# A change to a kernel

A Trainium2 kernel in raw Bass. Each change is traced through the code before it is run; then its result is given, and at the end why.

## The inputs

From the reference program:

~~~python
D_MODEL = 1024
BATCH = 1
SEQ = 256
DEPTH = 2
HEAD_DIM = 64
N_Q_HEADS = 8
N_KV_HEADS = 2
GQA_GROUP = N_Q_HEADS // N_KV_HEADS
WINDOW = 128
ROPE_THETA = 10000.0
RET_HEADS = 4
RET_QK_DIM = 128
RET_V_DIM = 2 * RET_QK_DIM
RET_CHUNK = 128
RET_THETA = 10000.0
D_FF = 4 * D_MODEL
EPS = 1e-6
ATT_Q = N_Q_HEADS * HEAD_DIM
ATT_KV = N_KV_HEADS * HEAD_DIM
RET_QK = RET_HEADS * RET_QK_DIM
RET_V = RET_HEADS * RET_V_DIM
SPLIT_SIZES = (ATT_Q, ATT_KV, ATT_KV, RET_QK, RET_QK, RET_V, RET_V, D_MODEL, D_MODEL)
W_IN = sum(SPLIT_SIZES)
SPLIT_POINTS = tuple(int(v) for v in np.cumsum(SPLIT_SIZES)[:-1])
ATT_WIDTH = D_MODEL // 2
HEAD_DIM_2 = 128
ATT_HEADS = ATT_WIDTH // HEAD_DIM_2
ROT_DIM = HEAD_DIM_2 // 4
ROPE_THETA_2 = 500000.0
MOBA_BLOCK = 256
MOBA_TOPK = 3
Q_CHUNK = 128
POOL_WIDTH = D_MODEL // 2
POOL_WINDOWS = (2, 4, 8, 16)
POOL_GROUPS = len(POOL_WINDOWS)
POOL_GROUP_W = POOL_WIDTH // POOL_GROUPS
EVEN_IN = 4 * ATT_WIDTH + 2 * POOL_WIDTH
S5_STATE = 64
def setup_inputs(seed=0):
    out = dict(first_inputs(seed))
    for name, value in second_inputs(seed + 1).items():
        if name != "x":
            out[name + "_2"] = value
    return out
def setup_inputs(seed=0):
    import zlib
    import numpy as np
    out = dict(_drawn_inputs(seed))
    spreads = {}
    factors = {'o_lam_re_2': 8.0,
     'o_b_re_2': 2.979,
     'o_b_im_2': 3.315,
     'o_c_re_2': 2.919,
     'o_c_im_2': 3.127,
     'o_glu_b_2': 8.0,
     'o_ln_b_2': 8.0}
    for name, (base, spread) in spreads.items():
        noise = np.random.default_rng([zlib.crc32(name.encode()), seed]).standard_normal(out[name].shape)
        drawn = base * np.exp(spread * noise) if base else spread * noise
        out[name] = jnp.asarray(drawn.astype(out[name].dtype))
    for name, factor in factors.items():
        out[name] = (out[name] * factor).astype(out[name].dtype)
    return out
~~~

## The kernel

This version passes the check below. Parts that the changes do not touch are left out, as marked.

~~~python
from contextlib import ExitStack
import concourse.bass as bass
import numpy as np
from concourse import mybir
F32 = mybir.dt.float32
F32R = mybir.dt.float32r
ALU = mybir.AluOpType
ACT = mybir.ActivationFunctionType
AX_X = mybir.AxisListType.X
P = 128
D = 1024
SEQ = 256
DEPTH = 2
T = SEQ // P
KD = D // P
COLS = 512
KP = 4
# ... lines 18 to 21 left out
Q_HEADS = 8
KV_HEADS = 2
PAIRS = Q_HEADS // 2
RET_HEADS = 4
RET_QK = 128
RET_V = 256
BLOCK = 32
BLOCKS = P // BLOCK
# ... lines 30 to 44 left out
TWO_PI = 6.2831850
# ... lines 46 to 58 stand in the diff
ARENA = 19968
# ... lines 60 to 68 stand in the diff
E_OUT_PIECE = E_PIECE + 12
# ... lines 70 to 91 left out
SPLIT_RING = 3
# ... lines 93 to 98 stand in the diff
    f = np.float32
# ... lines 100 to 104 left out
    half = HEAD // 2
# ... lines 106 to 117 left out
    before = np.where(part[None, :] > part[:, None], 0.0, NEG)
# ... lines 119 to 130 left out
    at, where = 0, {}
# ... lines 132 to 136 left out
def build_program(nc, ins, consts, where, out):
    ctx = ExitStack()
    with ctx:
        def sb(name, shape, dt=F32):
            return ctx.enter_context(nc.sbuf_tensor(name, shape, dt))
        def sem(name):
            return ctx.enter_context(nc.semaphore(name))
# ... lines 144 to 155 left out
        hT_hi, hT_lo = hT[:, :, 0, :], hT[:, :, 1, :]
        uT_at = nc.sbuf_base
        uT_hi = sb("uT_hi", [P, KD, SEQ], F32R)
        uT_lo = sb("uT_lo", [P, KD, SEQ], F32R)
# ... lines 160 to 174 left out
        arena_at = nc.sbuf_base
        arena = sb("arena", [P, STACK_AT + 4 * HALF * CONV_SPAN])
# ... lines 177 to 188 left out
        ret_ss = sb("ret_ss", [P, T, RET_HEADS])
        ret_ms = sb("ret_ms", [P, T, RET_HEADS])
        ret_rstd = sb("ret_rstd", [P, T, RET_HEADS])
# ... lines 192 to 218 left out
        def area(start, *shape):
            n = int(np.prod(shape))
            assert start + n <= ARENA, (start, shape)
            v = arena[:, start:start + n]
            if len(shape) == 2:
                return v.rearrange("p (a b) -> p a b", a=shape[0])
            if len(shape) == 3:
                return v.rearrange("p (a b c) -> p a b c", a=shape[0], b=shape[1])
            return v
        z_ret = area(0, T, 2 * RET_HEADS * RET_QK)
        z_att = area(2048, T, 768)
        z_rv = area(3584, T, D)
        z_rg = area(5632, T, D)
        z_ga = area(7680, T, D)
        z_gb = area(9728, T, D)
        aqT = area(11776, PAIRS, SEQ)
# ... lines 235 to 242 stand in the diff
        a_moved = area(15360, T * BLOCKS, A_SLOTS * BLOCK)
# ... lines 244 to 249 stand in the diff
        relu_buf = area(16384, 2, 512)
# ... lines 251 to 296 left out
        bank = ctx.enter_context(nc.psum_tensor("bank", [P, 8, 512], F32))
        OUT = [bank[:, 0, :], bank[:, 1, :]]
        YA_BANKS = [bank[:, i, :] for i in (2, 5)]
# ... lines 300 to 306 left out
        UP = [bank[:, i, :] for i in (0, 1, 6, 7)]
        UP_PAIR = [bank[:, 2 * i:2 * i + 2, :] for i in (0, 3)]
        ROWS_T = [bank[:, i, :] for i in (6, 7, 3, 4)]
        ACC = [[bank[:, 2, :], bank[:, 3, :]], [bank[:, 4, :], bank[:, 5, :]]]
# ... lines 311 to 332 left out
        out_free = [sem(f"out_free{i}") for i in range(2)]
# ... lines 334 to 348 left out
        turned_lo = sem("turned_lo")
# ... lines 350 to 356 left out
        aT_ready = sem("aT_ready")
        tanh_ready = sem("tanh_ready")
# ... lines 359 to 361 left out
        scores_read = sem("scores_read")
# ... lines 363 to 369 left out
        oT_hi = sem("oT_hi")
        oT_lo = sem("oT_lo")
        s_far_done = sem("s_far_done")
        s_far_ready = sem("s_far_ready")
        ret_done = sem("ret_done")
        ret_sq = sem("ret_sq")
# ... lines 376 to 381 stand in the diff
        up_hi = sem("up_hi")
# ... lines 383 to 460 left out
        def square_piece(w, c, half):
            return w.rearrange("(k p) n -> p k n", p=P)[:, half * KP:half * KP + KP, c * COLS:(c + 1) * COLS]
# ... lines 463 to 474 stand in the diff
            if n < O_OUT_USE:
                return GLU_PIECE + n - GLU_USE
            return O_OUT_PIECE + 2 * (n - O_OUT_USE) + 1
        def stat_count(n, t):
            if n in (2 * DEPTH + 2, 2 * DEPTH + 3):
# ... lines 480 to 486 stand in the diff
            else:
# ... lines 488 to 493 left out
        def rotate_pairs(eng, o, l, t, tmp, between=lambda part: None):
            for g in (RQ, RK):
                eng.wait_ge(out_free[t], l * USES + g + 1)
# ... lines 497 to 544 left out
        def _(sp):
# ... lines 546 to 567 left out
            def load(piece):
                if n[0] == 4:
                    small_inputs()
                    sp.dma_start(const[:, FIRST_TABLES:], consts[:, FIRST_TABLES:]).then_inc(const_landed, 16)
                p = n[0]
                if p == O_PIECE + 6:
                    sp.wait_ge(s5_turned, 4)
                elif RAW_SLOTS[p] in RAW_SLOTS[:p]:
                    piece_split(sp, raw_before(p))
                if p == 0:
                    for k in range(2):
                        sp.dma_start(raw[:, 0, k:k + 1, :], piece[:, k:k + 1, :]).then_inc(first_landed[k], 16)
                    sp.dma_start(raw[:, 0, KP // 2:KP, :], piece[:, KP // 2:KP, :]).then_inc(raw_landed[0], 16)
                    rows_of_x(1, x_landed)
                elif p == 1:
                    sp.dma_start(raw[:, 1, 0:KP // 2, :], piece[:, 0:KP // 2, :]).then_inc(second_landed, 16)
                    sp.dma_start(raw[:, 1, KP // 2:KP, :], piece[:, KP // 2:KP, :]).then_inc(raw_landed[1], 16)
                else:
                    sp.dma_start(raw_at(p)[:, :, 0:piece.shape[2]], piece).then_inc(raw_landed[RAW_SLOTS[p]], 16)
                n[0] += 1
            def store_rows(dst, src, done):
                sp.dma_start(dst, src).then_inc(done, 16)
            def fetch_blocks(dst, src, done):
                for b in range(BLOCKS):
                    at = slice(b * BLOCK, (b + 1) * BLOCK)
                    sp.dma_start(dst[at, :, :], src.rearrange("(u q) (b x) -> b q u x", q=BLOCK, b=BLOCKS)[b]).then_inc(done, 16)
            def blocks_moved(l, piece):
# ... lines 595 to 601 left out
                if piece == 14:
                    sp.wait_ge(rope_done[0], l + 1)
                    store_rows(a_bounce[0:P, :], a_rows[:, 0, :], a_stored[0])
                if piece == 15:
                    sp.wait_ge(rope_done[1], l + 1)
                    store_rows(a_bounce[P:2 * P, :], a_rows[:, 1, :], a_stored[1])
# ... lines 608 to 624 stand in the diff
                            sp.wait_ge(out_free[t], l * USES + USE_UP)
# ... lines 626 to 680 left out
        def _(pe):
# ... lines 682 to 686 left out
            def products(parts, start, stop, shared=False, rows_hi=None, rows_lo=None, amid=None):
                for i, (dst, a_hi, a_lo, b_hi, b_lo, rows_moving) in enumerate(parts):
                    first, last_one = start and i == 0, stop and i == len(parts) - 1
                    if rows_hi is not None:
                        rows_hi(i)
                    pe.matmul(dst, a_hi, b_hi, start=first, stop=False, skip_group_check=shared)
                    if rows_lo is None:
                        pe.matmul(dst, a_hi, b_lo, start=False, stop=False, skip_group_check=shared)
                        mm = pe.matmul(dst, a_lo, b_hi, start=False, stop=last_one, skip_group_check=shared)
                    elif rows_moving:
                        pe.matmul(dst, a_lo, b_hi, start=False, stop=False, skip_group_check=shared)
                    else:
                        pe.matmul(dst, a_hi, b_lo, start=False, stop=False, skip_group_check=shared)
                    if i == 1 and amid is not None:
                        amid()
                if rows_lo is not None:
                    for i, (dst, a_hi, a_lo, b_hi, b_lo, rows_moving) in enumerate(parts):
                        rows_lo(i)
                        last_one = stop and i == len(parts) - 1
                        if rows_moving:
                            mm = pe.matmul(dst, a_hi, b_lo, start=False, stop=last_one, skip_group_check=shared)
                        else:
                            mm = pe.matmul(dst, a_lo, b_hi, start=False, stop=last_one, skip_group_check=shared)
                return mm
# ... lines 711 to 725 left out
            def rows_turned(turn, k0):
                def wait(ready):
                    return lambda i: pe.wait_ge(ready, 4 * turn + (k0 + i) // 2 + 1) if i % 2 == 0 else None
                return {"rows_hi": wait(turned_hi), "rows_lo": wait(turned_lo)}
# ... lines 730 to 856 left out
            def turn_rows(src, ready, need, groups=((0,), (1,), (2, 3)), tiles=range(T)):
                for banks in groups:
                    for t in tiles:
                        for i in banks:
                            pe.wait_ge(ready(t), need(t, i))
                            for k in (2 * i, 2 * i + 1):
                                c = (k % 2) * SEQ + t * P
                                last = pe.transpose(ROWS_T[i][:, c:c + P], src[:, t, k * P:(k + 1) * P], ident)
                            if t == T - 1:
                                last.then_inc(turned, 1)
# ... lines 867 to 878 left out
            def window(l, g):
# ... lines 880 to 891 left out
                if g == 6:
                    pe.wait_ge(s_ret_ready, 2 * l + 1)
# ... lines 894 to 903 stand in the diff
                    for e, rows_e, kv in heads:
                        pe.matmul(bank[:, 6 + e, 0:P], aqT[rows_e, i, 0:P], akT[rows_e, kv, 0:P], start=True, stop=True)
                    for e, rows_e, kv in heads:
# ... lines 907 to 936 stand in the diff
                        for e in range(2):
                            kv = (2 * i + e) // (Q_HEADS // KV_HEADS)
                            v_at = slice(640 + kv * HEAD, 640 + (kv + 1) * HEAD)
# ... lines 940 to 955 stand in the diff
                s = [(p0 + i) % SPLIT_RING for i in range(2)]
# ... lines 957 to 963 stand in the diff
                    return pe.matmul(UP[j][:, 0:SEQ], w_lo[:, s[i], kk, at[j]], hT_hi[:, i * KP + kk, :], start=False,
                                     stop=(i == 1 and kk == KP - 1), skip_group_check=True)
                def upper_first():
                    parts = [(UP[0][:, 0:SEQ], w_hi[:, s[0], kk, at[0]], w_lo[:, s[0], kk, at[0]], hT_hi[:, kk, :], hT_lo[:, kk, :], True)
# ... lines 968 to 974 stand in the diff
# ... lines 975 to 1057 left out
            def mlp_down(l, f):
                pe.wait_ge(up_lo, 2 * (l * F_GROUPS + f + 1))
                for c in range(2):
# ... lines 1061 to 1063 left out
                    for t in range(T):
                        at = slice(t * P, (t + 1) * P)
                        k0 = (f % 2) * HALF
                        parts = [(ACC[t][c], uT_hi[:, k0 + j, at], uT_lo[:, k0 + j, at], w_hi[:, s, j, :], w_lo[:, s, j, :], False)
# ... lines 1068 to 1075 left out
            for l in range(DEPTH):
# ... lines 1077 to 1080 left out
                else:
                    turn_rows(x, lambda t: x_mlp, lambda t, i: 4 * (l - 1) + 2 * (i // 2) + t + 1)
                for g in range(W_IN_GROUPS):
                    if l == 0 and g == 1:
# ... lines 1085 to 1107 stand in the diff
                mlp_up(l, 1)
# ... lines 1109 to 1119 left out
            for i in range(4):
                for j in (2 * i, 2 * i + 1):
                    for t in range(T):
                        c = (j % 2) * SEQ + t * P
                        src = (zq, zk)[j // ATT2_HEADS][:, t, (j % ATT2_HEADS) * P:(j % ATT2_HEADS + 1) * P]
# ... lines 1125 to 1295 left out
        def _(act):
# ... lines 1297 to 1306 left out
            def step(p):
                split(p + AHEAD)
# ... lines 1309 to 1320 left out
            def turn_hi(ph, gain=None, scale=1.0, banks=range(4)):
                for i in banks:
                    act.wait_ge(turned, 4 * ph + i + 1)
                    if gain is None:
                        last = act.activation(hT_hi[:, 2 * i:2 * i + 2, :], ROWS_T[i].rearrange("p (k t) -> p k t", k=2), copy, scale=scale)
                    else:
                        for k in (2 * i, 2 * i + 1):
                            last = act.activation(hT_hi[:, k, :], ROWS_T[i][:, (k % 2) * SEQ:(k % 2 + 1) * SEQ], copy,
                                                  scale=vec[:, gain + k:gain + k + 1])
                    last.then_inc(turned_hi, 1)
# ... lines 1331 to 1344 left out
            for k in range(2, 4):
                last = act.activation(hT_hi[:, k, :], ROWS_T[1][:, (k % 2) * SEQ:(k % 2 + 1) * SEQ], copy,
                                      scale=vec[:, V_MIX + k:V_MIX + k + 1])
# ... lines 1348 to 1358 left out
            act.activation(w_hi[:, 1, KP // 2:KP, :], raw[:, 1, KP // 2:KP, :], copy).then_inc(hi_ready, 1)
# ... lines 1360 to 1364 left out
            def vectors_turned():
                act.wait_ge(vec_turned, 3)
                act.activation(vec[:, V_MLP:], bank[:, 5, V_MLP:V_ROWS], copy).then_inc(vec_ready, 1)
                act.activation(s5_dt[:, :], bank[:, 4, 0:S5_TILES], ACT.Exp).then_inc(vec_ready, 1)
                act.wait_ge(vec_ready, 3)
# ... lines 1370 to 1398 stand in the diff
            def group_out(l, g):
                n = l * USES + g
                def full(t):
                    return rstd[:, 2 * l, t:t + 1]
                def half(t):
                    return half_rstd[:, l, t:t + 1]
                if g == RQ:
                    for t in range(T):
# ... lines 1407 to 1410 left out
                        act.activation(z_ret[:, t, 0:512], OUT[t], copy, scale=full(t)).then_inc(out_free[t], 1)
# ... lines 1412 to 1428 left out
            def mlp_upper(l, f):
                for b in range(2):
# ... lines 1431 to 1434 left out
                    if f >= 2:
                        act.wait_ge(piece_used, l * PIECES + DOWN_PIECE[f - 2] + 2)
                    k = (f % 2) * HALF + 2 * b
                    act.activation(uT_hi[:, k:k + 2, :].rearrange("p k t -> p (k t)"), sq_buf[:, b, :], copy).then_inc(up_hi, 1)
# ... lines 1439 to 1466 stand in the diff
                for f in range(2):
# ... lines 1468 to 1470 left out
                for f in range(F_GROUPS):
# ... lines 1472 to 1474 left out
                    if l == DEPTH - 1 and f in (F_GROUPS - 3, F_GROUPS - 2):
                        act.wait_ge(s5_angles, 2)
                        table = (s5_sin, s5_cos)[f - (F_GROUPS - 3)][:, :, :].rearrange("p s t -> p (s t)")
                        act.activation(table, table, ACT.Sin, scale=TWO_PI).then_inc(s5_tables, 1)
# ... lines 1479 to 1490 left out
            def gained_squares(t, c):
                act.wait_ge(xg_ready, 2 * t + c + 1)
                act.activation(final_junk[:, 2 * t + c, :], xg[:, t, c * COLS:(c + 1) * COLS], ACT.Square, scale=D ** -0.5,
                               accum_out=ssq[:, fin + 1, t, c:c + 1]).then_inc(sq_done[t], 1)
# ... lines 1495 to 1642 left out
        def _(dve):
# ... lines 1644 to 1652 left out
            def step(p):
                split(p + AHEAD)
# ... lines 1655 to 1658 left out
            def turn_lo(ph, gain=None, scale=1.0, banks=range(4)):
                for i in banks:
                    dve.wait_ge(turned_hi, 4 * ph + i + 1)
                    for k in (2 * i, 2 * i + 1):
                        last = dve.scalar_tensor_tensor(
                            out=hT_lo[:, k, :], in0=ROWS_T[i][:, (k % 2) * SEQ:(k % 2 + 1) * SEQ],
                            scalar=scale if gain is None else vec[:, gain + k:gain + k + 1],
                            in1=hT_hi[:, k, :].bitcast(F32), op0=ALU.mult, op1=ALU.subtract)
                    last.then_inc(turned_lo, 1)
# ... lines 1668 to 1690 left out
            def half_lower(p, half, upper, count, done):
                k = slice(half * KP // 2, (half + 1) * KP // 2)
                dve.wait_ge(upper, count)
                dve.tensor_tensor(w_lo[:, p, k, :], raw[:, p, k, :], w_hi[:, p, k, :].bitcast(F32), ALU.subtract).then_inc(done, 1)
# ... lines 1695 to 1697 left out
            turn_lo(0, gain=V_MIX, banks=(2,))
            half_lower(1, 1, hi_ready, 2, lo_ready)
            turn_lo(0, gain=V_MIX, banks=(3,))
            def spread_dt():
                dve.wait_ge(ldt_landed, 16)
                dve.tensor_copy(dt_rows[:, :, :], log_dt[:, :].unsqueeze(2).broadcast_to([S5_TILES, 2, S5_STATE]))\
                   .then_inc(dt_spread, 1)
            def softmax(l, i):
                n = l * PAIRS + i
                dve.wait_ge(scores_done, n + 1)
                if n:
                    dve.wait_ge(probs_turned, n)
                for e in range(2):
                    ins_ = dve.scalar_tensor_tensor(out=probs[:, e, :], in0=bank[:, 6 + e, 0:384], scalar=float(HEAD) ** -0.5,
                                                    in1=tab("window"), op0=ALU.mult, op1=ALU.add)
                    if e == 0:
                        order.mark(ins_)
                ins_.then_inc(scores_read, 1)
                order.settle()
                dve.wait_ge(scores_read, n + 1)
                order.mark(dve.tensor_reduce(top[:, :, 0], probs[:, :, 0:P], AX_X, ALU.max))
                order.link(dve.tensor_reduce(top[:, :, 1], probs[:, :, P:3 * P], AX_X, ALU.max))
                s = sink[:, l, 2 * i:2 * i + 2].unsqueeze(2).broadcast_to([P, 2, T])
                order.link(dve.tensor_tensor(top[:, :, :], top[:, :, :], s, ALU.max))
                order.mark(dve.tensor_scalar(neg_top[:, :, :], top[:, :, :], -1.0, None, ALU.mult))
                dve.tensor_tensor(sink_gap[:, :, :], s, top[:, :, :], ALU.subtract).then_inc(top_ready, 1)
                dve.wait_ge(exp_done, n + 1)
                order.link(dve.tensor_tensor(den_all[:, :, :], den[:, :, :], sink_exp[:, :, :], ALU.add))
                order.link(dve.reciprocal(inv_den[:, :, :], den_all[:, :, :]))
                for e in range(2):
                    for t in range(T):
# ... lines 1729 to 1743 stand in the diff
            def window(l, g):
                if g == 1:
# ... lines 1746 to 1748 left out
                    rotate_pairs(dve, order, l, 0, z_ga, between=lambda part: step(l * PIECES + 2 * AQ + 1 + part))
# ... lines 1750 to 1777 stand in the diff
                dve.scalar_tensor_tensor(out=z[:, t, at], in0=z[:, t, at], scalar=1.0, in1=banks[t],
                                         op0=ALU.add, op1=ALU.mult).then_inc(out_free[t], 1)
            def mlp_square(l, f):
                n = l * USES + USE_UP + f
                for b in range(2):
# ... lines 1783 to 1786 left out
                    dve.tensor_tensor(halves, UP_PAIR[b][:, :, 0:SEQ], halves, ALU.add).then_inc(out_free[b], 1)
                    dve.wait_ge(out_free[b], n + 1)
# ... lines 1789 to 1838 left out
            def add_mlp(l, t, c):
                at = slice(c * COLS, (c + 1) * COLS)
                return dve.scalar_tensor_tensor(out=x[:, t, at], in0=ACC[t][c], scalar=rstd2[:, l, t:t + 1], in1=x[:, t, at],
                                                op0=ALU.mult, op1=ALU.add)
# ... lines 1843 to 1849 stand in the diff
                else:
# ... lines 1851 to 1854 left out
                dve.tensor_scalar(half_rstd[:, l, :], rstd[:, 2 * l, :], 0.5, None, ALU.mult).then_inc(half_ready, 1)
# ... lines 1856 to 1867 stand in the diff
                        spread_dt()
                    if g != 4:
                        window(l, g - 1)
                    if g != AQ:
                        step(p + 2 * g + 1)
                    if g in (RG0, RG1):
                        for t in range(T):
# ... lines 1875 to 1898 stand in the diff
                    for t in range(T):
# ... lines 1900 to 1906 stand in the diff
# ... lines 1907 to 2351 left out
    arrays, ins = {}, {}
# ... lines 2353 to 2357 left out
        ins[name] = nc.dram_tensor(f"in_{name}", a.shape, mybir.dt.from_np(a.dtype), kind="ExternalInput").ap()
# ... lines 2359 to 2365 left out
~~~

## The check

Each version is built for the chip and then run in the instruction-level simulator with its race detector on. The run must end, and the outputs must be finite and agree with the reference within bounds. A version can fail by a data race, a semaphore race, a deadlock, NaN or inf, wrong values, a read of memory that it has not written, or a refusal by the build. The simulator fills memory that was never written with NaN and refuses most reads of bytes that still belong to an earlier tile. The race detector takes semaphore waits and drains, with what follows from them, as order. Queue order serves between TensorE's matmuls and transposes, except in the row-tile case below; on another engine it does not order a compute instruction's write after an earlier compute instruction's read, whatever the distance. It also counts as data races, when nothing orders them, two engines on one PSUM bank and 32-partition quadrant, reads included; two matmuls from different row tiles of one tiling mode into one bank and quadrant; and two Pool instructions in which different Q7 cores both read or both write the same 16 partitions, the cores being counted from each operand's start partition. A wait on an engine's compute instruction covers its earlier compute instructions. Most reads of SBUF or PSUM bytes last written under another tensor's name are refused, padding included.

## Change 1, to the kernel above

~~~diff
--- before.py
+++ after.py
@@ -46,13 +46,15 @@
 TO_TURNS = float(np.float32(1.0 / (2.0 * np.pi)))
 ROUND = 12582912.0
 NEG = -1e30
+SCORES_AT, PROBS_AT, VALUES_AT = 7, 8, 9
+RET_BANKS = ((2, 5), (4, 3))
 RQ, RK, AQ, AKV, RV0, RV1, RG0, RG1, GA0, GA1, GB0, GB1 = range(12)
 W_IN_START = (768, 1280, 0, 512, 1792, 2304, 2816, 3328, 3840, 4352, 4864, 5376)
 W_IN_GROUPS = len(W_IN_START)
 AKV_WIDTH = 256
-PIECE_A = 2 * W_IN_GROUPS
-PIECE_B = PIECE_A + 2
-PIECE_O = PIECE_B + 4
+PIECE_B = 2 * W_IN_GROUPS
+PIECE_A = PIECE_B + 4
+PIECE_O = PIECE_A + 2
 PIECE_MLP = PIECE_O + 4
 UP_PIECE = [PIECE_MLP] + [PIECE_MLP + 4 * f - 2 for f in range(1, F_GROUPS)]
 DOWN_PIECE = [PIECE_MLP + 4 + 4 * f for f in range(F_GROUPS - 1)] + [PIECE_MLP + 4 * F_GROUPS - 2]
@@ -60,9 +62,9 @@
 RAW_THIRD = 8192
 STACK_AT = 19580
 PIECES = PIECE_MLP + 4 * F_GROUPS
-USE_YA = W_IN_GROUPS
-USE_YB = USE_YA + 2
-USE_O = USE_YB + 2
+USE_YB = W_IN_GROUPS
+USE_YA = USE_YB + 2
+USE_O = USE_YA + 2
 USE_UP = USE_O + 2
 USES = USE_UP + F_GROUPS
 E_PIECE = DEPTH * PIECES
@@ -93,6 +95,8 @@
 AHEAD = 2
 V_MIX, V_MLP, V_LRE, V_LIM, V_PSC, V_D, V_GLUB, V_LNG, V_LNB, V_ROWS = (
     0, 16, 32, 48, 64, 68, 72, 80, 84, 88)
+PHASES = 3
+X_PHASE, M_PHASE, MLP_PHASE = range(PHASES)
 KEPT_TABLES = ("ident", "minus_half", "odd_group_row", "odd_group_state", "stacked_eye")
 LATE_TABLES = ("causal", "att2_cos", "att2_sin", "pool_first")
 def shape_constants():
@@ -235,8 +239,12 @@
         akT = area(12800, KV_HEADS, SEQ)
         rqT = area(13312, RET_HEADS, SEQ)
         rkT = area(14336, RET_HEADS, SEQ)
-        s_far = area(15360, RET_HEADS * P)
-        s_ret = area(15872, T, RET_HEADS * P)
+        s_far = area(1024, RET_HEADS * P)
+        s_ret = area(0, T, RET_HEADS * P)
+        h_moved = area(3584, T * BLOCKS, RET_V)
+        r_rows = area(13312, KD, SEQ)
+        o_hi = nc.alloc_sbuf_tensor_at("o_hi", [P, PAIRS, SEQ], F32R, offset=arena_at)
+        o_lo = nc.alloc_sbuf_tensor_at("o_lo", [P, PAIRS, SEQ], F32R, offset=arena_at + PAIRS * SEQ * 4)
         rT = area(13312, 2 * RET_HEADS, SEQ)
         aT = area(11776, PAIRS + KV_HEADS, SEQ)
         r_moved = area(5632, T * BLOCKS, 2 * RET_HEADS * BLOCK)
@@ -244,6 +252,7 @@
         a_rows = area(16896, T, BLOCKS * A_SLOTS * BLOCK)
         r_bounce = nc.dram_tensor("r_bounce", [T * P, 2 * RET_HEADS * RET_QK], F32, kind="Internal").ap()
         a_bounce = nc.dram_tensor("a_bounce", [T * P, BLOCKS * A_SLOTS * BLOCK], F32, kind="Internal").ap()
+        h_bounce = nc.dram_tensor("h_bounce", [T * P, D], F32, kind="Internal").ap()
         probs = area(18432, 2, 384)
         probsT = area(19200, 2, 384)
         rg_tanh = z_ga[:, :, 0:512]
@@ -376,6 +385,11 @@
         ret_mean = sem("ret_mean")
         ret_scale = sem("ret_scale")
         r_ready = sem("r_ready")
+        h_stored = sem("h_stored")
+        h_blocks = sem("h_blocks")
+        r_turned = sem("r_turned")
+        r_hi = sem("r_hi")
+        r_lo = sem("r_lo")
         m_ready = sem("m_ready")
         up_half = sem("up_half")
         up_sq = sem("up_sq")
@@ -463,12 +477,14 @@
         def last_piece(n):
             l, u = divmod(n, USES)
             if l < DEPTH:
+                if u < USE_YB:
+                    return l * PIECES + 2 * u + 1
                 if u < USE_YA:
-                    return l * PIECES + 2 * u + 1
-                if u < USE_YB:
+                    return l * PIECES + PIECE_B + 2 * (u - USE_YB) + 1
+                if u < USE_O:
                     return l * PIECES + PIECE_A + u - USE_YA
                 if u < USE_UP:
-                    return l * PIECES + PIECE_B + 2 * (u - USE_YB) + 1
+                    return l * PIECES + PIECE_O + 2 * (u - USE_O) + 1
                 return l * PIECES + UP_PIECE[u - USE_UP] + 1
             if n < GLU_USE:
                 return E_PIECE + 2 * (n - E_USE) + 1
@@ -480,7 +496,7 @@
                 return T * (2 * DEPTH + 1) + 2 * t + n - 2 * DEPTH - 1
             return T * (n if n <= 2 * DEPTH else n - 1) + t + 1
         def tile_turns(m, t, i):
-            return 4 * 4 * DEPTH + 2 * T * m + 2 * t + i + 1
+            return 4 * PHASES * DEPTH + 2 * T * m + 2 * t + i + 1
         def piece_split(eng, p):
             if p in POOL_PIECES:
                 eng.wait_ge(lo_pool_ready, POOL_PIECES.index(p) + 1)
@@ -608,17 +624,28 @@
                     for t in range(T):
                         sp.wait_ge(a_stored[t], 16 * (l + 1))
                         fetch_blocks(a_moved[:, t * BLOCKS:(t + 1) * BLOCKS, :], a_bounce[t * P:(t + 1) * P, :], a_blocks)
+                if piece == 23:
+                    for t in range(T):
+                        sp.wait_ge(r_ready, 2 * l + t + 1)
+                        store_rows(h_bounce[t * P:(t + 1) * P, :], h[:, t, :], h_stored)
+            def row_blocks_piece(w, c, half):
+                return w.rearrange("(p k) n -> p k n", p=P)[:, half * KP:half * KP + KP, c * COLS:(c + 1) * COLS]
             for l in range(DEPTH):
                 for g in range(W_IN_GROUPS):
                     for half in range(2):
                         load(w_in_piece(l, g, half))
                         blocks_moved(l, 2 * g + half)
                 for c in range(2):
+                    for half in range(2):
+                        load(row_blocks_piece(ins["w_b"][l], c, half))
+                        if c == half == 0:
+                            sp.wait_ge(h_stored, 16 * T * (l + 1))
+                            fetch_blocks(h_moved, h_bounce, h_blocks)
+                for c in range(2):
                     load(square_piece(ins["w_a"][l], c, 0))
-                for w in ("w_b", "w_out"):
-                    for c in range(2):
-                        for half in range(2):
-                            load(square_piece(ins[w][l], c, half))
+                for c in range(2):
+                    for half in range(2):
+                        load(square_piece(ins["w_out"][l], c, half))
                 for f in range(-2, F_GROUPS):
                     if l == DEPTH - 1 and f == 0:
                         for t in range(T):
@@ -894,10 +921,16 @@
                     for hd in range(RET_HEADS):
                         last = pe.matmul(bank[:, 3, hd * P:(hd + 1) * P], rkT[:, hd, 0:P], rqT[:, hd, P:SEQ], start=True, stop=True)
                     last.then_inc(s_far_done, 1)
-                    pe.wait_ge(aT_ready, l + 1)
-                if 6 <= g < 6 + PAIRS:
-                    i = g - 6
+                    for hd in range(RET_HEADS):
+                        last = pe.matmul(bank[:, RET_BANKS[0][hd // 2], (hd % 2) * RET_V:(hd % 2 + 1) * RET_V],
+                                         s_ret[:, 0, hd * P:(hd + 1) * P], z_rv[:, 0, hd * RET_V:(hd + 1) * RET_V],
+                                         start=True, stop=True)
+                    last.then_inc(ret_done, 1)
+                if SCORES_AT <= g < SCORES_AT + PAIRS:
+                    i = g - SCORES_AT
                     n = l * PAIRS + i
+                    if i == 0:
+                        pe.wait_ge(aT_ready, l + 1)
                     if n:
                         pe.wait_ge(scores_read, n)
                     heads = [(e, slice(e * HEAD, (e + 1) * HEAD), (2 * i + e) // (Q_HEADS // KV_HEADS)) for e in range(2)]
@@ -907,30 +940,34 @@
                         last = pe.matmul(bank[:, 6 + e, P:3 * P], aqT[rows_e, i, P:SEQ], akT[rows_e, kv, :],
                                          start=True, stop=True)
                     last.then_inc(scores_done, 1)
-                if g == 10:
-                    pe.wait_ge(scores_read, l * PAIRS + PAIRS)
+                if g == 7:
+                    pe.wait_ge(s_far_ready, l + 1)
                     for hd in range(RET_HEADS):
-                        last = pe.matmul(bank[:, 6 + hd // 2, (hd % 2) * RET_V:(hd % 2 + 1) * RET_V],
-                                         s_ret[:, 0, hd * P:(hd + 1) * P], z_rv[:, 0, hd * RET_V:(hd + 1) * RET_V],
-                                         start=True, stop=True)
+                        dst = bank[:, RET_BANKS[1][hd // 2], (hd % 2) * RET_V:(hd % 2 + 1) * RET_V]
+                        pe.matmul(dst, s_ret[:, 1, hd * P:(hd + 1) * P], z_rv[:, 1, hd * RET_V:(hd + 1) * RET_V],
+                                  start=True, stop=False)
+                        last = pe.matmul(dst, s_far[:, hd * P:(hd + 1) * P], z_rv[:, 0, hd * RET_V:(hd + 1) * RET_V],
+                                         start=False, stop=True)
                     last.then_inc(ret_done, 1)
-                if 7 <= g < 7 + PAIRS:
-                    n = l * PAIRS + g - 7
+                if PROBS_AT <= g < PROBS_AT + PAIRS:
+                    n = l * PAIRS + g - PROBS_AT
                     pe.wait_ge(probs_ready, n + 1)
-                    if g > 7:
+                    if g == PROBS_AT:
+                        pe.wait_ge(r_ready, 2 * l + 1)
+                    else:
                         pe.wait_ge(probsT_even, n)
                         pe.wait_ge(probsT_odd, n)
                     for e in range(2):
                         for b in range(3):
                             last = pe.transpose(bank[:, (2, 5)[e], b * P:(b + 1) * P], probs[:, e, b * P:(b + 1) * P], ident)
                     last.then_inc(probs_turned, 1)
-                if 8 <= g < 8 + PAIRS:
-                    i = g - 8
+                if VALUES_AT <= g < VALUES_AT + PAIRS:
+                    i = g - VALUES_AT
                     n = l * PAIRS + i
                     pe.wait_ge(probsT_even, n + 1)
                     pe.wait_ge(probsT_odd, n + 1)
                     if i == 0:
-                        pe.wait_ge(s_far_ready, l + 1)
+                        pe.wait_ge(r_ready, 2 * l + T)
                     else:
                         pe.wait_ge(oT_lo, n)
                     for t, to, b in ((0, slice(0, SEQ), slice(0, 2 * P)), (1, slice(P, SEQ), slice(2 * P, 3 * P))):
@@ -940,16 +977,6 @@
                             last = pe.matmul(bank[e * HEAD:(e + 1) * HEAD, 3, to], z_att[:, t, v_at],
                                              probsT[:, e, b], start=(t == 0), stop=(t == 1), skip_group_check=True)
                     last.then_inc(pv_done, 1)
-                if g == 11:
-                    for hd in range(RET_HEADS):
-                        if hd == 2:
-                            pe.wait_ge(oT_lo, l * PAIRS + PAIRS)
-                        dst = bank[:, (4, 3)[hd // 2], (hd % 2) * RET_V:(hd % 2 + 1) * RET_V]
-                        pe.matmul(dst, s_ret[:, 1, hd * P:(hd + 1) * P], z_rv[:, 1, hd * RET_V:(hd + 1) * RET_V],
-                                  start=True, stop=False)
-                        last = pe.matmul(dst, s_far[:, hd * P:(hd + 1) * P], z_rv[:, 0, hd * RET_V:(hd + 1) * RET_V],
-                                         start=False, stop=True)
-                    last.then_inc(ret_done, 1)
             def mlp_up(l, f):
                 n, p0 = l * USES + USE_UP + f, l * PIECES + UP_PIECE[f]
                 at = [slice(j * P, (j + 1) * P) for j in range(HALF)]
@@ -957,7 +984,7 @@
                 def both(i, j, kk):
                     k = i * KP + kk
                     if f == 0 and j == 0 and kk % 2 == 0:
-                        pe.wait_ge(turned_lo, 4 * (4 * l + 3) + k // 2 + 1)
+                        pe.wait_ge(turned_lo, 4 * (PHASES * l + MLP_PHASE) + k // 2 + 1)
                     pe.matmul(UP[j], w_hi[:, s[i], kk, at[j]], hT[:, k, :, :].rearrange("p e t -> p (e t)"),
                               start=(i == kk == 0), stop=False, skip_group_check=True)
                 def remainder(i, j, kk):
@@ -968,7 +995,7 @@
                              for kk in range(KP)]
                     piece_ready(p0)
                     out_ready(n, 0)
-                    products(parts, True, False, shared=True, **rows_turned(4 * l + 3, 0))
+                    products(parts, True, False, shared=True, **rows_turned(PHASES * l + MLP_PHASE, 0))
                     out_ready(n, 1)
                 def blocks_of(i, blocks):
                     for j in blocks:
@@ -1085,23 +1112,25 @@
                         second_group()
                     elif l or g:
                         tokens_out(l * USES + g, l * PIECES + 2 * g, 2, hT_hi, hT_lo,
-                                   width=AKV_WIDTH if g == AKV else COLS, turn=4 * l if g == 0 else None)
+                                   width=AKV_WIDTH if g == AKV else COLS, turn=PHASES * l + X_PHASE if g == 0 else None)
                     window(l, g)
+                pe.wait_ge(r_hi, l + 1)
+                pe.wait_ge(r_lo, l + 1)
+                for c in range(2):
+                    tokens_out(l * USES + USE_YB + c, l * PIECES + PIECE_B + 2 * c, 2, uT_hi, uT_lo)
+                    if c == 0:
+                        window(l, W_IN_GROUPS)
                 pe.wait_ge(oT_lo, PAIRS * (l + 1))
-                tokens_out(l * USES + USE_YA, l * PIECES + PIECE_A, 1, uT_hi, uT_lo)
-                tokens_out(l * USES + USE_YA + 1, l * PIECES + PIECE_A + 1, 1, uT_hi, uT_lo, banks=YA_BANKS,
+                tokens_out(l * USES + USE_YA, l * PIECES + PIECE_A, 1, o_hi, o_lo)
+                tokens_out(l * USES + USE_YA + 1, l * PIECES + PIECE_A + 1, 1, o_hi, o_lo, banks=YA_BANKS,
                            banks_free=lambda: pe.wait_ge(probsT_odd, l * PAIRS + PAIRS))
-                turn_rows(h, lambda t: r_ready, lambda t, i: 2 * l + t + 1)
-                for c in range(2):
-                    tokens_out(l * USES + USE_YB + c, l * PIECES + PIECE_B + 2 * c, 2, hT_hi, hT_lo,
-                               turn=4 * l + 1 if c == 0 else None)
                 def turn_sum(groups, tiles=range(T)):
                     turn_rows(h, lambda t: m_ready, lambda t, i: 4 * l + 2 * (i // 2) + t + 1, groups=groups, tiles=tiles)
                 turn_sum(((0,), (1,)))
                 turn_sum(((2, 3),), tiles=(0,))
                 for c in range(2):
                     tokens_out(l * USES + USE_O + c, l * PIECES + PIECE_O + 2 * c, 2, hT_hi, hT_lo,
-                               turn=4 * l + 2 if c == 0 else None,
+                               turn=PHASES * l + M_PHASE if c == 0 else None,
                                amid=(lambda: turn_sum(((2, 3),), tiles=(1,))) if c == 0 else None)
                 turn_rows(x, lambda t: out_free[t], lambda t, i: l * USES + USE_O + i // 2 + 1)
                 mlp_up(l, 0)
@@ -1370,29 +1399,29 @@
             def window(l, g):
                 if l == 0 and g == 1:
                     vectors_turned()
-                if 7 <= g < 7 + PAIRS:
-                    n = l * PAIRS + g - 7
+                if PROBS_AT <= g < PROBS_AT + PAIRS:
+                    n = l * PAIRS + g - PROBS_AT
                     act.wait_ge(probs_turned, n + 1)
                     if n:
                         act.wait_ge(pv_done, n)
                     act.activation(probsT[:, 0, :], bank[:, 2, 0:384], copy).then_inc(probsT_even, 1)
-                if 8 <= g < 8 + PAIRS:
-                    i = g - 8
+                if VALUES_AT <= g < VALUES_AT + PAIRS:
+                    i = g - VALUES_AT
                     act.wait_ge(pv_done, l * PAIRS + i + 1)
-                    act.activation(uT_hi[:, i, :], bank[:, 3, 0:SEQ], copy).then_inc(oT_hi, 1)
-                if 6 <= g < 6 + PAIRS:
-                    n = l * PAIRS + g - 6
+                    act.activation(o_hi[:, i, :], bank[:, 3, 0:SEQ], copy).then_inc(oT_hi, 1)
+                if SCORES_AT <= g < SCORES_AT + PAIRS:
+                    n = l * PAIRS + g - SCORES_AT
                     act.wait_ge(top_ready, n + 1)
                     for e in range(2):
                         for t in range(T):
                             p_at = probs[:, e, 0:P] if t == 0 else probs[:, e, P:3 * P]
                             act.activation(p_at, p_at, ACT.Exp, bias=neg_top[:, e, t:t + 1], accum_out=den[:, e, t:t + 1])
                     act.activation(sink_exp[:, :, :], sink_gap[:, :, :], ACT.Exp).then_inc(exp_done, 1)
-                if g in (10, 11):
-                    t = g - 10
+                if g in (6, 7):
+                    t = g - 6
                     act.wait_ge(ret_done, 2 * l + t + 1)
                     for hd in range(RET_HEADS):
-                        src = bank[:, ((6, 7), (4, 3))[t][hd // 2], (hd % 2) * RET_V:(hd % 2 + 1) * RET_V]
+                        src = bank[:, RET_BANKS[t][hd // 2], (hd % 2) * RET_V:(hd % 2 + 1) * RET_V]
                         last = act.activation(h[:, t, hd * RET_V:(hd + 1) * RET_V], src, ACT.Square,
                                               accum_out=ret_ss[:, t, hd:hd + 1])
                     last.then_inc(ret_sq, 1)
@@ -1439,28 +1468,33 @@
             for l in range(DEPTH):
                 p = l * PIECES
                 if l:
-                    turn_hi(4 * l, gain=V_MIX + KD * l)
+                    turn_hi(PHASES * l + X_PHASE, gain=V_MIX + KD * l)
                     for t in range(T):
                         squares(2 * l, t, 1)
                 for g in range(W_IN_GROUPS):
                     if l or g:
                         step(p + 2 * g)
                     window(l, g - 1)
+                    if g == W_IN_GROUPS - 1:
+                        act.wait_ge(r_turned, l + 1)
+                        act.activation(uT_hi[:, :, :], r_rows, copy).then_inc(r_hi, 1)
                     if g != RQ:
                         step(p + 2 * g + 1)
                     group_out(l, g)
                 window(l, W_IN_GROUPS - 1)
-                step(p + PIECE_A)
-                step(p + PIECE_A + 1)
-                turn_hi(4 * l + 1)
-                for i in range(4):
+                step(p + PIECE_B)
+                step(p + PIECE_B + 1)
+                window(l, W_IN_GROUPS)
+                for i in range(2, 4):
                     step(p + PIECE_B + i)
-                turn_hi(4 * l + 2, scale=0.5)
+                for i in range(2):
+                    step(p + PIECE_A + i)
+                turn_hi(PHASES * l + M_PHASE, scale=0.5)
                 for c in range(2):
                     step(p + PIECE_O + 2 * c)
                     step(p + PIECE_O + 2 * c + 1)
                     if c == 1:
-                        turn_hi(4 * l + 3, gain=V_MLP + KD * l)
+                        turn_hi(PHASES * l + MLP_PHASE, gain=V_MLP + KD * l)
                     for t in range(T):
                         act.wait_ge(out_free[t], l * USES + USE_O + c + 1)
                         squares(2 * l + 1, t, c)
@@ -1729,15 +1763,18 @@
                         p_at = probs[:, e, 0:P] if t == 0 else probs[:, e, P:3 * P]
                         last = dve.tensor_scalar(p_at, p_at, inv_den[:, e, t:t + 1], None, ALU.mult)
                 last.then_inc(probs_ready, 1)
-            def retention_out(l, t):
+            def retention_mean(l, t):
                 dve.wait_ge(ret_sq, 2 * l + t + 1)
                 dve.tensor_scalar(ret_ms[:, t, :], ret_ss[:, t, :], 4.0 / RET_V, 4.0 * EPS, ALU.mult, ALU.add).then_inc(ret_mean, 1)
+            def retention_rows(l, t):
                 dve.wait_ge(ret_scale, 2 * l + t + 1)
                 for hd in range(RET_HEADS):
                     at = slice(hd * RET_V, (hd + 1) * RET_V)
-                    src = bank[:, ((6, 7), (4, 3))[t][hd // 2], (hd % 2) * RET_V:(hd % 2 + 1) * RET_V]
-                    last = dve.scalar_tensor_tensor(out=h[:, t, at], in0=src, scalar=ret_rstd[:, t, hd:hd + 1],
-                                                    in1=z_rg[:, t, at], op0=ALU.mult, op1=ALU.mult)
+                    src = bank[:, RET_BANKS[t][hd // 2], (hd % 2) * RET_V:(hd % 2 + 1) * RET_V]
+                    last = dve.scalar_tensor_tensor(out=h[:, t, at].rearrange("p (s f) -> p f s", f=BLOCK),
+                                                    in0=src.rearrange("p (f s) -> p f s", f=BLOCK), scalar=ret_rstd[:, t, hd:hd + 1],
+                                                    in1=z_rg[:, t, at].rearrange("p (f s) -> p f s", f=BLOCK),
+                                                    op0=ALU.mult, op1=ALU.mult)
                 last.then_inc(r_ready, 1)
             def turn_blocks(dst, src, slots):
                 return dve.transpose(dst.rearrange("p s (u q) -> p u s q", q=BLOCK), src.rearrange("p u (s f) -> p u s f", s=slots))
@@ -1750,28 +1787,31 @@
                 if g == 3:
                     rotate_halves(dve, order, l, 0, z_ga)
                 if g == 5:
-                    dve.wait_ge(aT_ready, l + 1)
                     for n in range(T):
                         dve.wait_ge(s_ret_done, 2 * l + n + 1)
                         dve.tensor_tensor(s_ret[:, n, :], bank[:, 3 + n, :], tab("decay"), ALU.mult).then_inc(s_ret_ready, 1)
                 if g == 6:
                     dve.wait_ge(s_far_done, l + 1)
                     dve.tensor_tensor(s_far, bank[:, 3, :], tab("decay_far"), ALU.mult).then_inc(s_far_ready, 1)
-                if 7 <= g < 7 + PAIRS:
-                    n = l * PAIRS + g - 7
+                    retention_mean(l, 0)
+                if PROBS_AT <= g < PROBS_AT + PAIRS:
+                    n = l * PAIRS + g - PROBS_AT
                     dve.wait_ge(probs_turned, n + 1)
                     if n:
                         dve.wait_ge(pv_done, n)
                     dve.tensor_copy(probsT[:, 1, :], bank[:, 5, 0:384]).then_inc(probsT_odd, 1)
-                if 8 <= g < 8 + PAIRS:
-                    i = g - 8
+                if VALUES_AT <= g < VALUES_AT + PAIRS:
+                    i = g - VALUES_AT
                     dve.wait_ge(oT_hi, l * PAIRS + i + 1)
-                    dve.tensor_tensor(uT_lo[:, i, :], bank[:, 3, 0:SEQ], uT_hi[:, i, :].bitcast(F32), ALU.subtract)\
+                    dve.tensor_tensor(o_lo[:, i, :], bank[:, 3, 0:SEQ], o_hi[:, i, :].bitcast(F32), ALU.subtract)\
                        .then_inc(oT_lo, 1)
-                if 6 <= g < 6 + PAIRS:
-                    softmax(l, g - 6)
-                if g == 10:
-                    retention_out(l, 0)
+                if g == 7:
+                    retention_rows(l, 0)
+                    retention_mean(l, 1)
+                if SCORES_AT <= g < SCORES_AT + PAIRS:
+                    softmax(l, g - SCORES_AT)
+                if g == 7:
+                    retention_rows(l, 1)
             def gated(c, z, n, t, banks=OUT):
                 whole(dve, n, t)
                 at = slice(c * COLS, (c + 1) * COLS)
@@ -1843,7 +1883,7 @@
             for l in range(DEPTH):
                 p = l * PIECES
                 if l:
-                    turn_lo(4 * l, gain=V_MIX + KD * l)
+                    turn_lo(PHASES * l + X_PHASE, gain=V_MIX + KD * l)
                 if l:
                     for t in range(T):
                         row_mean(2 * l, t)
@@ -1856,12 +1896,15 @@
                 for g in range(W_IN_GROUPS):
                     if g == 4:
                         window(l, g - 1)
-                    if g == 6:
+                    if g == SCORES_AT:
                         dve.wait_ge(a_blocks, 16 * T * BLOCKS * (l + 1))
                         turn_blocks(aT, a_moved, A_SLOTS).then_inc(aT_ready, 1)
                     if g == 5:
                         dve.wait_ge(r_blocks, 16 * BLOCKS * (l + 1))
                         turn_blocks(rT, r_moved, 2 * RET_HEADS).then_inc(rT_ready, 1)
+                    if g == W_IN_GROUPS - 1:
+                        dve.wait_ge(h_blocks, 16 * BLOCKS * (l + 1))
+                        turn_blocks(r_rows, h_moved, KD).then_inc(r_turned, 1)
                     if g != AKV and (l or g):
                         step(p + 2 * g)
                     if l == 0 and g == 1:
@@ -1875,24 +1918,25 @@
                             dve.wait_ge(tanh_ready, 4 * l + 2 * (g - RG0) + t + 1)
                             dve.scalar_tensor_tensor(out=z_rg[:, t, (g - RG0) * COLS:(g - RG0 + 1) * COLS], in0=rg_tanh[:, t, :],
                                                      scalar=1.0, in1=OUT[t], op0=ALU.add, op1=ALU.mult).then_inc(out_free[t], 1)
+                dve.wait_ge(r_hi, l + 1)
+                dve.tensor_tensor(uT_lo[:, :, :], r_rows, uT_hi[:, :, :].bitcast(F32), ALU.subtract).then_inc(r_lo, 1)
                 window(l, W_IN_GROUPS - 1)
-                for c in range(2):
-                    step(p + PIECE_A + c)
-                    if c == 0:
-                        retention_out(l, 1)
-                    for t in range(T):
-                        gated(c, z_ga, l * USES + USE_YA + c, t, banks=(OUT, YA_BANKS)[c])
-                turn_lo(4 * l + 1)
                 for c in range(2):
                     step(p + PIECE_B + 2 * c)
                     step(p + PIECE_B + 2 * c + 1)
-                    n = l * USES + USE_YB + c
                     for t in range(T):
-                        gated(c, z_gb, n, t)
+                        gated(c, z_gb, l * USES + USE_YB + c, t)
+                    if c == 0:
+                        window(l, W_IN_GROUPS)
+                for c in range(2):
+                    step(p + PIECE_A + c)
+                    n = l * USES + USE_YA + c
+                    for t in range(T):
+                        gated(c, z_ga, n, t, banks=(OUT, YA_BANKS)[c])
                         dve.wait_ge(out_free[t], n + 1)
                         at = slice(c * COLS, (c + 1) * COLS)
                         dve.tensor_tensor(h[:, t, at], z_ga[:, t, at], z_gb[:, t, at], ALU.add).then_inc(m_ready, 1)
-                turn_lo(4 * l + 2, scale=0.5)
+                turn_lo(PHASES * l + M_PHASE, scale=0.5)
                 for c in range(2):
                     step(p + PIECE_O + 2 * c)
                     step(p + PIECE_O + 2 * c + 1)
@@ -1900,7 +1944,7 @@
                         whole(dve, l * USES + USE_O + c, t)
                         at = slice(c * COLS, (c + 1) * COLS)
                         dve.tensor_tensor(x[:, t, at], OUT[t], x[:, t, at], ALU.add).then_inc(out_free[t], 1)
-                turn_lo(4 * l + 3, gain=V_MLP + KD * l)
+                turn_lo(PHASES * l + MLP_PHASE, gain=V_MLP + KD * l)
                 for t in range(T):
                     row_mean(2 * l + 1, t)
                 dve.wait_ge(mean_ready, stat_count(2 * l + 1, T - 1))
~~~

### Trace

1. Hunks in order.
 - Constants: `PIECE_B`=24, `PIECE_A`=28, `PIECE_O`=30. The uses are swapped the same way, and `PHASES`=3.
 - Areas: `s_ret` 0..1024, `s_far` 1024..1536, `h_moved` 3584..5632, `r_rows` 13312..15360. `o_hi` and `o_lo` are placed over arena words 0..2048. `h_bounce` is new.
 - Semaphores: `h_stored`, `h_blocks`, `r_turned`, `r_hi`, `r_lo`. `last_piece` and `tile_turns` are renumbered.
 - SP: stores `h`, fetches blocks, and loads `w_b` rows as `(p k)`.
 - PE: retention moves to windows 6 and 7 on banks (2,5) and (4,3). Scores start at 7, probs at 8, values at 9. YB comes before YA.
 - ACT: the same shifts, plus `uT_hi` written from `r_rows`.
 - DVE: retention is split into mean and rows. `aT` turns at g=7, `r_rows` at g=11, and m is summed in YA.

2. Does the new layout give the right feature to each weight row? `retention_rows` puts head value f*8+s at column s*32+f. `fetch_blocks` puts head b on partitions 32b..32b+31, with u=8 and x=256. `turn_blocks` then gives partition 32b+f, slot s, which is feature 256b+8f+s = 8p+s. `row_blocks_piece` uses `(p k)` with k=8, so it matches. Values are consistent.

3. Counts. `h_stored` gets 2 DMAs of 16, and SP waits for 32(l+1). `h_blocks` gets 4 DMAs of 16, and DVE waits for 64(l+1). Both waits take the whole total, as the Trainium skill requires of DMA semaphores. Layer 1 stores start after `r_ready` of layer 1, which DVE reaches after its layer 0 `h_blocks` wait, so `h_bounce` is not rewritten early.

4. Turn phases. Layer 0 uses 0, 1, 2 and layer 1 uses 3, 4, 5, which makes 24 turns. `tile_turns` starts at 4*3*2=24. The printed users agree.

5. Arena overlaps. `s_ret` overwrites `z_ret` in DVE window 5, after the loop at g=5 waited for all `r_blocks`; the visible fetch form covers both tiles. The lines that store to `r_bounce` are left out. `a_moved` no longer touches `s_ret`, so the removed `aT_ready` wait has no remaining object. `h_moved` over `z_rv` is written after `r_ready` 2l+2, hence after `ret_done` 2l+2, when PE has read `z_rv`. `r_rows` over `rqT` and `rkT` follows the same chain.

6. Is `o_hi` read under its own name? ACT writes four slots of 256 words (4096 bytes) and DVE fills `o_lo` from byte 4096. Each is written whole before YA, behind `oT_lo` 4(l+1). `o_hi` is first written after `pv_done`, and PE issues that product after the last `s_ret` read. Layer 1 rewrites both halves of `z_ret` by RQ and RK.

7. PSUM. In window 6 PE writes banks 2 and 5, ACT squares them, and DVE reads them in window 7. PE window 8 waits `r_ready` 2l+1 before the probs turns. In window 7 banks 4 and 3 are reused behind `s_far_ready`, which follows both `s_ret` reads. Values in bank 3 wait `r_ready` 2l+2. YA's second half on (2,5) waits `probsT_odd` 4. No bank conflict remains.

8. Is `z_rv` complete for PE window 6? `tokens_out` of g=6 needs six evacuations of each output bank, so RV0 and RV1 are in.

9. Deadlock at the g=11 loop. SP reaches piece 23 and waits `r_ready` 2l+2, which comes from window 7 and needs only pieces 14 and 15. DVE waits `h_blocks` before `step(22)`; piece 24 needs a slot released by earlier splits. ACT issues `step(22)` and window 10 before it waits `r_turned`. PE waits `r_hi` and `r_lo` after window 11, and DVE gives `r_lo` before its own window 11. Window 12 follows YB0 on PE and on DVE. No cycle appears.

10. Now `z_rg`, read much earlier than before. DVE writes it at g=6 and g=7: `out=z_rg[:, t, ...]` with `.then_inc(out_free[t], 1)`. The read is `in1=z_rg[:, t, at]...` in `retention_rows`. What orders the DVE write of columns 512..1023 before the DVE read for t=0? The DVE sequence in layer 0 is: loop g=7 does window 6 with `retention_mean(l, 0)`, then `step(15)`, then RG1 into `z_rg`; loop g=8 does `step(16)`, then window 7 with `retention_rows(l, 0)`.

11. `retention_rows(l, 0)` waits `ret_scale` ≥ 1. That value follows `ret_mean` 1, incremented before the RG1 writes, so it cannot cover them. `ret_done` 1 comes from PE window 6, before any RG1 product. `step(16)` splits piece 18, whose slot was last piece 15; use of piece 15 does not wait for the RG1 evacuation. The split's own lines are left out, but neither that use nor `tanh_ready` follows the DVE write.

12. For t=1 the case differs. `retention_mean(l, 1)` stands after the RG1 writes on DVE, and `ret_scale` 2 follows its increment, so that wait covers both `z_rg` tiles. In the version before, `retention_out(l, 0)` came in window 10 behind `ret_done` from PE's g=10, whose `tokens_out` had waited `out_free` past RG1. The move removes that order for t=0 only.

13. Does queue order close it? The Trainium skill says the DVE drain does not make a same-engine read after write safe without a semaphore, although one intervening operation removed the stale read in measurement. The t=1 write and the split's instructions stand between. The check counts waits and drains, and the kernel itself waits `out_free[t]` before rereading `z_ga`. The `z_rg` read has no such wait.

14. Remaining `h` accesses: ACT's squares precede the DVE rows by `ret_sq`. The m sum follows `h_blocks`, so the SP reads are over.

15. Layout, counts, banks and waits across engines hold. The leading fault is the DVE read of `z_rg[:, 0, 512:1024]` in `retention_rows(l, 0)` with no wait that covers the RG1 write. The forecast is a data race reported there. The reservation is that the detector may accept a distant read after write on one queue.

Verdict before the run: it fails with a data race (chance of passing: 42 in 100).

### Result

The version failed with a data race.

~~~text
RaceCondition: Single-core race (core 0)
READ(arena) without proper synchronization with prior op WRITE(arena) which is DVE instruction #58, but this READ is only synchronized with DVE instructions through #56.
Prior Instruction I-7747 : DVE TensorScalarPtr wait:S[tanh_ready]>=3 out=[dt.float32@arena_set+6144:[[24124, 128], [1, 512]]] in=[dt.float32@arena_set+7680:[[24124, 128], [1, 512]], 1, dt.float32@bank_set:[[4096, 128], [1, 512]]] op0=AluOpType.add reverse0=False op1=AluOpType.mult reverse1=False apply_transpose=False is_tensor_scalar_addr=False is_scalar_tensor_tensor=True is_tensor_tensor_scan=False negate_second_output=False  update:S[out_free0]++1
Current Instruction I-7755 : DVE TensorScalarPtr out=[dt.float32@h_sb_set+512:[[2048, 128], [1, 32], [32, 8]]] in=[dt.float32@bank_set+2560:[[4096, 128], [1, 256]], dt.float32@ret_rstd_set+2:[[8, 128], [1, 1]], dt.float32@arena_set+6144:[[24124, 128], [1, 256]]] op0=AluOpType.mult reverse0=False op1=AluOpType.mult reverse1=False apply_transpose=False is_tensor_scalar_addr=False is_scalar_tensor_tensor=True is_tensor_tensor_scan=False negate_second_output=False 
~~~

## Trying a fix

Steps 10 to 13 found it. I-7747, instruction #58, is the RG1 write at arena+6144 = 5632+512; I-7755 is head 2 of `retention_rows(l, 0)`, reading it while synchronized only through #56. A wait on RG1's `out_free[t]` increment must precede the read.

~~~diff
--- before.py
+++ after.py
@@ -1769,4 +1769,5 @@
             def retention_rows(l, t):
                 dve.wait_ge(ret_scale, 2 * l + t + 1)
+                dve.wait_ge(out_free[t], l * USES + RG1 + 1)
                 for hd in range(RET_HEADS):
                     at = slice(hd * RET_V, (hd + 1) * RET_V)
~~~

The RG1 write itself raises `out_free[t]` to `l * USES + 8`, and window 7 follows it on DVE, so the wait covers both halves of `z_rg` and cannot deadlock. A later GA0 increment likely stands behind PE's own wait for that count, so no semaphore race is expected. The main risk is another fault in the moved areas or banks that this race hid, since left-out lines carry part of that order. Chance of passing: 77 in 100.

The patched version deadlocked.

~~~text
DeadlockException: Deadlock detected!
simulate(): machine quiescent with 42 timeline(s) still parked — deadlock:
  core 0 I-1091: parked on DeviceAcquire { device: Engine { engine: PE, component: WAIT_STAGE }, role: OTHER, parts: DeviceParts { mask: 65535, mode: 0 } }
  core 0 I-1091: parked on SemWait { wait: SyncWait { sync_type: semaphore, id: 165, ant_name: Some("scores_read"), wait_mode: sem_ge_imm, wait_value: Some(1), wait_reg: None }, receive_overhead_ns: 29 }
  core 0 I-1092: parked on DeviceAcquire { device: Engine { engine: PE, component: WAIT_STAGE }, role: OTHER, parts: DeviceParts { mask: 65535, mode: 0 } }
  core 0 I-1093: parked on DeviceAcquire { device: Engine { engine: PE, component: WAIT_STAGE }, role: OTHER, parts: DeviceParts { mask: 65535, mode: 0 } }
[cut]
~~~

### A second try, on top of the first

The first cause and patch were right: the race is gone, and a deadlock that it hid shows. The message, cut before any DVE line, parks PE I-1091 on `scores_read` 1, the wait `pe.wait_ge(scores_read, n)` of window 8 in layer 0. Only `softmax(0, 0)` raises it. In DVE window 7 that call stands after the change's `retention_mean(l, 1)`, which waits for `ret_sq` 2. ACT gives `ret_sq` 2 in its window 7, but only after `act.wait_ge(top_ready, n + 1)`, and `top_ready` 1 comes from `softmax(0, 0)`. DVE and ACT thus wait for each other; step 9 missed it. The softmax must come before the `ret_sq` wait. Placing the second mean directly before `retention_rows(l, 1)` supplies this and keeps ACT's order.

~~~diff
--- before.py
+++ after.py
@@ -1809,8 +1809,8 @@
                 if g == 7:
                     retention_rows(l, 0)
-                    retention_mean(l, 1)
                 if SCORES_AT <= g < SCORES_AT + PAIRS:
                     softmax(l, g - SCORES_AT)
                 if g == 7:
+                    retention_mean(l, 1)
                     retention_rows(l, 1)
             def gated(c, z, n, t, banks=OUT):
~~~

DVE now raises `top_ready` 1, ACT answers with `exp_done` 1 and then `ret_sq` 2, and the mean follows. PE window 7 needs only `aT_ready` and `s_far_ready`, both given earlier on DVE. Counts do not change, and the mean still follows the RG1 writes. The risk lies in the left-out producer of `ret_scale`, whose place in its engine's order is not printed, and in later races not yet reached, such as those over reused arena words. Chance of passing: 74 in 100.

The patched version passed the check.

The run confirms both hunks together on the simulator, not on a chip. The first was also run alone and ended in the deadlock; the second was not tested alone. They cure the race and the cycle. DVE gives up doing the t=1 mean before the softmax.

Try 2's "must come before the `ret_sq` wait" is too strong: ACT's squares could precede its `top_ready` wait. Its "needs only" omits `scores_read` 4 in layer 1. Both forecasts guessed at left-out lines.

## Why change 1 failed

In the check, a DVE write is ordered before a later DVE read by a drain between them, or by a wait that follows from an increment on the write or on a later DVE compute instruction; the first message shows that queue order does not count. `ret_scale` 1 answers a `ret_mean` raised before RG1's write, so it could not serve. Before the change the read stood in window 10, behind a `ret_done` that PE gave after RG1's evacuation.

The second fault follows another rule: two in-order engines deadlock when each waits for an increment that the other gives only after its own wait. The change brought the squares for t=1 and the first softmax into one window 7. Before it, no window held both: the softmaxes stood in windows 6 to 9, and ACT's retention squares in windows 10 and 11.

The Trainium skill calls a same-engine read after write unsafe without a semaphore, yet measured that one intervening DVE operation removed the stale read. The t=1 write and heads 0 and 1 intervene here, so harm on a chip is unclear.

The trace in hindsight. Steps 10 and 11 decided the first result, which settles the reservation in step 15.

Step 9, "No cycle appears", is false. In window 7 DVE waited for `ret_sq` 2 before `softmax`, while ACT waited for `top_ready` 1 before its squares. The race stopped the first run before this cycle; the second run met it.

Step 9, "needs only pieces 14 and 15", is also false: DVE's `step(16)`, which splits piece 18, precedes window 7. Step 15, "waits across engines hold", repeats the missed cycle.

Steps 5 and 11 rested partly on left-out lines, and said so.

To carry over. When a DVE read moves earlier past other DVE writes, find the drain after the last write of its bytes, or the semaphore increment on that write or on a later DVE compute instruction that the read waits for, directly or through other engines. When windows are shifted so that two blocks share one, compare the order of waits and increments inside that window on both engines.
